# A change to a kernel

A Trainium2 kernel in raw Bass. Each change is traced through the code before it is run; then its result is given, and at the end why.

## The inputs

From the reference program:

~~~python
D_MODEL = 1024
BATCH = 1
SEQ = 256
DEPTH = 2
HEAD_DIM = 64
MIX_WIDTH = D_MODEL
DIFF_WIDTH = MIX_WIDTH // 2
MOBA_WIDTH = MIX_WIDTH - DIFF_WIDTH
DIFF_HEADS = DIFF_WIDTH // (2 * HEAD_DIM)
DIFF_V_DIM = 2 * HEAD_DIM
MOBA_HEADS = MOBA_WIDTH // HEAD_DIM
PROJ_WIDTH = 3 * DIFF_WIDTH + 3 * MOBA_WIDTH
N_BIAS_HEADS = DIFF_HEADS + MOBA_HEADS
D_FF = ((8 * D_MODEL // 3 + 127) // 128) * 128
CONV_WIDTH = 3
DIFF_Q_BLOCK = 128
MOBA_BLOCK = 256
MOBA_TOPK = 3
MOBA_Q_CHUNK = 64
REL_BUCKETS = 32
REL_MAX_EXACT = REL_BUCKETS // 2
REL_MAX_DISTANCE = 1024
NORM_EPS = 1e-6
GRID_W = 64
CTX_LEN = 256
MIX_WIDTH_2 = D_MODEL
A_HEADS = MIX_WIDTH_2 // (2 * HEAD_DIM)
A_WIDTH = A_HEADS * HEAD_DIM
DECAY_LORA = 64
ICLR_LORA = 64
GATE_LORA = 128
B_HEADS = MIX_WIDTH_2 // (2 * HEAD_DIM)
B_KV_HEADS = 2
WINDOW = 128
BLOCK = 128
C_HEADS = MIX_WIDTH_2 // (2 * HEAD_DIM)
NA_KH = 8
NA_KW = 16
NA_QC = 16
NA_KC = 32
D_HEADS = MIX_WIDTH_2 // (2 * HEAD_DIM)
D_KV_HEADS = 2
def setup_inputs(seed=0):
    out = dict(first_inputs(seed))
    for name, value in second_inputs(seed + 1).items():
        if name != "x":
            out[name + "_2"] = value
    return out
def setup_inputs(seed=0):
    import zlib
    import numpy as np
    out = dict(_drawn_inputs(seed))
    spreads = {}
    factors = {'ln_attn_g': 3.881,
     'qk_norm_g': 5.699,
     'diff_subln_g': 6.801,
     'ln_ffn_g': 4.736,
     'conv_b': 4.69,
     'g_post_mix_2': 13.652,
     'g_pre_ff_2': 11.17,
     'g_post_ff_2': 16.459,
     'a_w2_2': 22.273,
     'a_a0_2': 6.065,
     'a_gn_w_2': 24.531,
     'a_gn_b_2': 56.944,
     'b_sink_2': 45.798,
     'c_rpb_2': 10.391,
     'd_q_gain_2': 8.0,
     'd_k_gain_2': 8.0,
     'a_k_k_2': 2.757,
     'a_r_k_2': 4.145}
    for name, (base, spread) in spreads.items():
        noise = np.random.default_rng([zlib.crc32(name.encode()), seed]).standard_normal(out[name].shape)
        drawn = base * np.exp(spread * noise) if base else spread * noise
        out[name] = __import__('jax').numpy.asarray(drawn.astype(out[name].dtype))
    for name, factor in factors.items():
        out[name] = (out[name] * factor).astype(out[name].dtype)
    return out
~~~

## The kernel

This version passes the check below. Parts that the changes do not touch are left out, as marked.

~~~python
import math
from contextlib import ExitStack
import numpy as np
import concourse.bass as bass
from concourse import mybir
F32 = mybir.dt.float32
U8 = mybir.dt.uint8
ALU = mybir.AluOpType
ACT = mybir.ActivationFunctionType
AX_X = mybir.AxisListType.X
P = 128
D = 1024
KT = D // P
SEQ = 256
TT = SEQ // P
DEPTH = 2
HD = 64
REL_BUCKETS = 32
N_BIAS = 12
D_FF = 2816
FT = D_FF // P
# ... lines 22 to 27 stand in the diff
GN_EPS = 64e-5
NEG = -1e30
SCALE = HD ** -0.5
LAMBDA_INIT = [0.8 - 0.6 * math.exp(-0.3 * i) for i in range(DEPTH)]
CH = 64
NCH = 2 * SEQ // CH
DECAY = math.exp(-0.5)
RING = 5
SLOT = 4 * 512
GRID_W, NA_KH, NA_KW = 64, 8, 16
# ... lines 38 to 82 left out
def packed(parts):
    at, where = 0, {}
# ... lines 85 to 88 left out
KEEP, KEEP_AT = packed(constants()[0])
FIRST, FIRST_AT = packed(constants()[1])
MASKS, MASKS_AT = packed(constants()[2])
# ... lines 92 to 102 left out
def first_and_second_block(nc, I, consts, out):
    with ExitStack() as ctx:
        def sb(name, shape, dt=F32):
            return ctx.enter_context(nc.sbuf_tensor(name, shape, dt))
        made = {}
        def sem(name):
            if name not in made:
                made[name] = ctx.enter_context(nc.semaphore(name))
            return made[name]
        ring = sb("ring", [P, RING, SLOT])
# ... lines 113 to 116 left out
        masks = sb("masks", [P, MASKS.shape[1]], U8)
        mod = sb("mod", [P, DEPTH, 6 * KT, 2])
        mod_gain = sb("mod_gain", [P, DEPTH, 2, KT, 2])
        mod_gate = sb("mod_gate", [P, DEPTH, 2, KT, 2])
# ... lines 121 to 130 stand in the diff
        t5_scratch = nc.dram_tensor("t5_scratch", [N_BIAS, 384], F32, kind="Internal").ap()
        def const(name):
            at, n = KEEP_AT[name]
            return keep[:, at:at + n]
        def mask(name):
            at, n = MASKS_AT[name]
            return masks[:, at:at + n]
        ident, head_ones, flip64, ones = const("ident"), const("head_ones"), const("flip64"), const("ones")
        stat_at = [0]
# ... lines 140 to 146 stand in the diff
                self.at = at
            def take(self, *shape):
                n = int(np.prod(shape))
                v = arena[:, self.at:self.at + n]
                self.at += n
                assert self.at <= n_arena, self.at
                if len(shape) == 2:
                    v = v.rearrange("p (a b) -> p a b", a=shape[0])
                elif len(shape) == 3:
                    v = v.rearrange("p (a b c) -> p a b c", a=shape[0], b=shape[1])
                elif len(shape) == 4:
                    v = v.rearrange("p (a b c d) -> p a b c d", a=shape[0], b=shape[1], c=shape[2])
                return v
# ... lines 160 to 166 left out
        def col(name, i=0, n=1):
            if name == "conv_w":
                return pcol[:, 4 + i // P, i % P:i % P + n]
            g, r = param_at[name]
            return pcol[:, g, r + i:r + i + n]
        acc_at, tr_at, sc_at = {}, {}, {}
        fills = [0, 0, 0]
        def stage(key, acc=0, tr=0, sc=0):
            acc_at[key], tr_at[key], sc_at[key] = fills
            fills[0] += acc
            fills[1] += tr
            fills[2] += sc
        acc_full, tr_full, sc_full = sem("acc_full"), sem("tr_full"), sem("sc_full")
# ... lines 180 to 182 left out
        POOLS = {"acc": (banks, acc_full, acc_drained), "tr": (trs, tr_full, tr_drained), "sc": (scs, sc_full, sc_drained)}
        def bank(pool, f):
            return POOLS[pool][0][f % len(POOLS[pool][0])]
        def claim(pe, pool, f):
            b, _, drained = POOLS[pool]
            if f >= len(b):
                pe.wait_ge(drained[f % len(b)], f // len(b))
            return b[f % len(b)]
        def filled(eng, pool, f):
            b, full, _ = POOLS[pool]
            eng.wait_ge(full, f + 1)
            return b[f % len(b)]
        def drain(pool, f):
            _, _, drained = POOLS[pool]
            return drained[f % len(drained)]
        def wait_drained(eng, pool, f):
            _, _, drained = POOLS[pool]
            eng.wait_ge(drained[f % len(drained)], f // len(drained) + 1)
        chunks = []
        release = []
        chunk_at = {}
        partial = [0]
        chunk_read = sem("chunk_read")
        def plan_tok(key, w, kts, f0, blocks):
            chunk_at[key] = len(chunks)
            n = w.shape[1]
            view = w.rearrange("(k p) n -> p k n", p=P)
            for c, tts in enumerate(blocks):
                f0 += len(tts)
                for k0 in range(0, kts, 4):
                    chunks.append(view[:, k0:min(k0 + 4, kts), 512 * c:min(512 * c + 512, n)])
                    if k0 + 4 >= kts:
                        release.append((acc_full, f0))
                    else:
                        partial[0] += 1
                        release.append((chunk_read, partial[0]))
        def plan_feat(key, w, cols, fills_of):
            chunk_at[key] = len(chunks)
            view = w.rearrange("(k p) n -> p k n", p=P)
# ... lines 222 to 243 stand in the diff
            stage(("norm", key), tr=4)
        def pairs(ncols):
            return [(c, min(c + 256, ncols)) for c in range(0, ncols, 256)]
        for l in range(DEPTH):
            plan_norm(("attn", l))
            stage(("qkv", l), acc=12, tr=8)
            plan_tok(("qkv", l), I["w_in"][l], KT, acc_at[("qkv", l)], [LAT] * 6)
            stage(("att1", l), acc=32, tr=16, sc=16)
            stage(("yT1", l), tr=4)
# ... lines 253 to 262 stand in the diff
            return [acc_at[key] + min(i + 2, n) for i in range(0, n, 2)]
        plan_norm(("mix", 0, 1))
        plan_norm(("mix", 0, 0))
        stage("projA", acc=AT)
        plan_feat("projA", I["w_in_even_2"][0][:, 0:A_IN], pairs(A_IN), pair_fills("projA", AT))
        stage("projB", acc=8, tr=8)
        plan_tok("projB", I["w_in_even_2"][0][:, A_IN:A_IN + 768], KT, acc_at["projB"], [ALL] * 2)
# ... lines 270 to 276 stand in the diff
                stage(("chunk", d, s), acc=28, tr=3)
        stage("rwkv_out", acc=8, tr=8)
        stage("post_mix0", acc=4 + 8)
# ... lines 280 to 304 left out
        r1 = Region()
        t5_bias = r1.take(N_BIAS, SEQ)
        xn = r1.take(TT, D)
        at1 = r1.at
        hT = r1.take(KT, SEQ)
# ... lines 310 to 315 left out
        y1 = r1.take(TT, D)
        yT1 = r1.take(KT, SEQ)
        r1b = Region(at1 + KT * SEQ)
# ... lines 319 to 325 stand in the diff
        lrow = r0.take(520)
        lprod = r0.take(2 * DEPTH * HD)
        lsum = r0.take(8)
# ... lines 329 to 335 stand in the diff
        norm_ss = norm_ms = norm_rs = stats(2 * 16)
        norm_summed, norm_mean, norm_rstd, norm_xn = (
            sem("norm_summed"), sem("norm_mean"), sem("norm_rstd"), sem("norm_xn"))
        dve_chain = sem("dve_chain")
# ... lines 340 to 344 left out
        def norm_act(act, key, src, ready):
            n = norm_n[key]
            ready(act)
            if n:
                act.wait_ge(tr_full, tr_at[("norm", [k for k in norm_n if norm_n[k] == n - 1][0])] + 4)
# ... lines 350 to 352 left out
        def norm_pool(pool, key):
            n = norm_n[key]
            pool.wait_ge(norm_mean, n + 1)
            pool.tensor_tensor(norm_rs[:, 2 * n:2 * n + 2], norm_ms[:, 2 * n:2 * n + 2], half[:, 0:2],
                               ALU.pow).then_inc(norm_rstd, 1)
        def norm_dve(dve, key, src, ready, gain, shift, dst):
# ... lines 359 to 367 left out
            for g in range(4):
                f = tr_at[("norm", key)] + g
                ps = filled(dve, "tr", f)
                for i in range(2):
                    kt = 2 * g + i
# ... lines 373 to 375 left out
        def norm_pe(pe, key):
            n = norm_n[key]
            for g in range(4):
                f = tr_at[("norm", key)] + g
                ps = claim(pe, "tr", f)
                for i in range(2):
                    for tt in range(TT):
                        if g == 0 and i == 0:
                            pe.wait_ge(norm_xn, 2 * n + tt + 1)
                        kt = 2 * g + i
# ... lines 386 to 422 left out
        class Attention:
# ... lines 424 to 446 left out
            def turn(self, pe, u):
                pe.wait_ge(att_comb, self.base + u + 1)
                b = self.blocks(u)
                for i in range(self.tr[u + 1] - self.tr[u]):
                    ps = claim(pe, "tr", self.tr[u] + i)
                    for n, (m, kb) in enumerate(b[4 * i:4 * i + 4]):
                        ins = pe.transpose(ps[:, n * P:(n + 1) * P], self.prob[:, u % 2, m, kb * P:(kb + 1) * P], ident)
                    ins.then_inc(tr_full, 1)
# ... lines 455 to 564 left out
        def setup_act_dma(act):
# ... lines 566 to 572 left out
            for g, group in enumerate(PARAM_GROUPS):
                r = 0
                for name, n in group:
                    src = I[name]
                    letters = "abcd"[:len(src.shape)]
                    flat = src.rearrange(" ".join(letters) + " -> (" + " ".join(letters) + ")") if len(letters) > 1 else src
                    if name in HALF_ROWS:
                        for hd in range(2):
                            act.dma_start(prow[r:r + n, g, hd * HD:(hd + 1) * HD],
                                          flat.rearrange("(n c) -> n c", c=HD)).then_inc(params_landed, 16)
# ... lines 583 to 590 left out
        def setup_pool(pool):
            pool.memset(prow[:, :, :], 0.0).then_inc(params_cleared, 1)
            pool.memset(half[:, :], -0.5).then_inc(half_set, 1)
            pool.wait_ge(half_set, 1)
        def setup_pe(pe):
            pe.wait_ge(keep_landed, 32)
            pe.wait_ge(params_landed, 16 * n_param_dmas)
            for i in range(2):
                f = tr_at["params"] + i
                ps = claim(pe, "tr", f)
# ... lines 601 to 606 stand in the diff
            pe.wait_ge(rows_landed, 48)
            pe.wait_ge(first_landed, 16)
            f = acc_at["t5"]
            pe.matmul(claim(pe, "acc", f)[0:N_BIAS, 0:384], relb[0:REL_BUCKETS, :], first_const("bucket_hot")[0:REL_BUCKETS, :],
                      start=True, stop=True).then_inc(acc_full, 1)
            pe.wait_ge(t5_landed, 16)
            for i in range(N_BIAS // 2):
                ps = claim(pe, "acc", f + 1 + i)
                pe.matmul(ps[:, :], first_const("flip"), hankel[:, 2 * i:2 * i + 2, :], start=True, stop=True).then_inc(acc_full, 1)
        def setup_dve(dve):
            dve.wait_ge(keep_landed, 32)
            dve.tensor_copy(masks[:, :], mask_rows[:, :]).then_inc(masks_set, 1)
            for i in range(2):
                f = tr_at["params"] + i
# ... lines 621 to 626 stand in the diff
            link(dve, dve.tensor_tensor(prods, lam[:, :, 0, :], lam[:, :, 1, :], ALU.mult))
            dve.tensor_reduce(lsum[0:1, 0:4], prods, AX_X, ALU.add).then_inc(lam_prod, 1)
            dve.wait_ge(lam_exp, 1)
# ... lines 630 to 634 left out
            dve.tensor_copy(bcast[:, :], ps[:, 0:10]).then_inc(bcast_set, 1)
            dve.wait_ge(bcast_set, 1)
            dve.tensor_scalar(neg_sink[:, :], bcast[:, 2:10], -1.0, None, ALU.mult).then_inc(drain("acc", acc_at["bcast"]), 1)
            f = acc_at["t5"]
            dve.tensor_copy(t5_vec[0:N_BIAS, :], filled(dve, "acc", f)[0:N_BIAS, 0:384]).then_inc(drain("acc", f), 1)
            for i in range(N_BIAS // 2):
                ps = filled(dve, "acc", f + 1 + i)
# ... lines 642 to 651 stand in the diff
            act.dma_start(t5_scratch, t5_vec[0:N_BIAS, :]).then_inc(t5_stored, 16)
            act.wait_ge(t5_stored, 16)
# ... lines 654 to 700 stand in the diff
                                         ALU.add, ALU.mult)
                dve.tensor_tensor(mod_gate[:, l, w], gate, col(post, KT * l, KT).unsqueeze(2).broadcast_to([P, KT, 2]),
                                  ALU.mult).then_inc(mod_ready, 1)
        QK = {0: 0, 1: 1, 3: 2, 4: 3}
        PREV = {1: 0, 2: 1, 4: 3, 5: 4}
        qk_squared, qk_mean, qk_rstd = sem("qk_squared"), sem("qk_mean"), sem("qk_rstd")
        qk_ss = qk_ms = qk_rs = stats(8 * 8)
        def qkv_pe(pe, l):
            norm_wait(pe, ("attn", l))
            g = chunk_at[("qkv", l)]
            for cb in range(6):
                f = acc_at[("qkv", l)] + 2 * cb
                for k0 in (0, 4):
                    w = landed(pe, g)
                    g += 1
                    for tt in range(TT):
# ... lines 717 to 720 left out
                        if k0:
                            ins.then_inc(acc_full, 1)
                    if k0 == 0:
                        ins.then_inc(chunk_read, 1)
# ... lines 725 to 737 left out
        def qkv_act(act, l):
            for cb in range(6):
# ... lines 740 to 749 left out
                if cb in PREV and QK[PREV[cb]] % 2 == 1:
                    for tt in range(TT):
                        t, ps, dst = qk_turned(act, l, 2 * QK[PREV[cb]] + tt)
# ... lines 753 to 758 left out
        def qkv_dve(dve, l):
            for cb in range(6):
# ... lines 761 to 777 left out
                if cb in PREV and QK[PREV[cb]] % 2 == 0:
                    for tt in range(TT):
                        t, ps, dst = qk_turned(dve, l, 2 * QK[PREV[cb]] + tt)
# ... lines 781 to 825 left out
        def yT1_pe(pe, l, att):
# ... lines 827 to 829 left out
            for g in range(4):
                f = tr_at[("yT1", l)] + g
                ps = claim(pe, "tr", f)
                for i in range(2):
                    for tt in range(TT):
                        kt = 2 * g + i
                        ins = pe.transpose(ps[:, i * SEQ + tt * P:i * SEQ + (tt + 1) * P], y1[:, tt, kt * P:(kt + 1) * P], ident)
                ins.then_inc(tr_full, 1)
        def yT1_dve(dve, l):
            for g in range(4):
                f = tr_at[("yT1", l)] + g
                ps = filled(dve, "tr", f)
                dst = yT1[:, 2 * g:2 * g + 2, :].rearrange("p a b -> p (a b)")
# ... lines 843 to 851 left out
        def add_dve(dve, f0):
            for hf in range(2):
                for tt in range(TT):
# ... lines 855 to 857 left out
                    dve.tensor_tensor(x, x, ps[:, :], ALU.add).then_inc(drain("acc", f), 1)
        conv_scaled, conv_done, act_done, g_done = sem("conv_scaled"), sem("conv_done"), sem("act_done"), sem("g_done")
# ... lines 860 to 874 stand in the diff
            for i in range(FT + 1):
                n = FT * l + i
                if i < FT:
# ... lines 878 to 880 left out
                    for s in range(2):
                        act.activation(conv[:, i % 2, s, :], ps[:, s * SEQ:(s + 1) * SEQ], ACT.Identity,
                                       bias=col("conv_b", l * 2 * FT + s * FT + i), scale=conv_col(l, 2, i, s)).then_inc(conv_scaled, 1)
                if i >= 1:
                    wait_drained(act, "acc", acc_at[("up1", l)] + i - 1)
                    act.activation(act_g[:, (i - 1) % 2, :], conv[:, (i - 1) % 2, 0, :], ACT.Silu).then_inc(act_done, 1)
        def up1_dve(dve, l):
            for i in range(FT):
                f = acc_at[("up1", l)] + i
                dve.wait_ge(conv_scaled, 2 * (FT * l + i) + 2)
                ps = bank("acc", f)
                for j, back in ((1, 1), (0, 2)):
                    for s in range(2):
                        c = conv[:, i % 2, s, back:SEQ]
                        ins = dve.scalar_tensor_tensor(c, ps[:, s * SEQ:(s + 1) * SEQ - back], conv_col(l, j, i, s), c, ALU.mult, ALU.add)
# ... lines 896 to 901 stand in the diff
                pool.tensor_tensor(gT[:, i, :], act_g[:, i % 2, :], conv[:, i % 2, 1, :], ALU.mult).then_inc(g_done, 1)
        def down1_pe(pe, l):
            pe.wait_ge(g_done, FT * (l + 1))
# ... lines 905 to 922 left out
        r3 = Region(0)
        kk = r3.take(4, S2)
        kd_sum = r3.take(4, S2)
# ... lines 926 to 929 left out
        r3 = Region(at_rwkv)
        lc = r3.take(4, S2)
        kka = r3.take(4, S2)
# ... lines 933 to 940 left out
        nq = r3.take(4, 4, P)
        xi = r3.take(4, P)
        xiT = r3.take(4, P)
        yi = r3.take(4, P)
# ... lines 945 to 951 stand in the diff
        y_st = yT[:, 0:4, :].rearrange("p j (c v) -> p j c v", c=NCH)
        def tail(at):
            r = Region(at)
            return r.take(4, D), r.take(2, D), r.take(2, KT, P), r.at
        o_mix0, gate_mix0, diag_mix0, _ = tail(at2)
# ... lines 957 to 962 left out
        ctx_landed, lora_landed, g2_landed = sem("ctx_landed"), sem("lora_landed"), sem("g2_landed")
        near_landed = sem("near_landed")
# ... lines 965 to 969 left out
        shift_mid_set, shift_scaled, lora_in = sem("shift_mid_set"), sem("shift_scaled"), sem("lora_in")
# ... lines 971 to 1024 left out
        def dup_heads(ps, n=2):
# ... lines 1026 to 1066 left out
        def yTB_pe(pe):
            for key in ("attBl", "attBc"):
                for u in (6, 7):
                    wait_drained(pe, "sc", sc_at[key] + u)
            for tt in ALL:
# ... lines 1072 to 1075 left out
                ins.then_inc(tr_full, 1)
        def yTB_act(act):
            for tt in ALL:
# ... lines 1079 to 1122 stand in the diff
                pe.wait_ge(lora_in, 1)
            s = slice(d * 64, d * 64 + 64)
            for j in range(4):
                for i, x in enumerate((pA[s, 12, :], pA[s, 13, :])):
                    ps = claim(pe, "acc", acc_at[("prep", d)] + 2 * j + i)
                    pe.matmul(ps[:, :], lora[s, i, j * P:(j + 1) * P], x, start=True, stop=True).then_inc(acc_full, 1)
        def prep_act(act, d):
            if d:
                act.wait_ge(acc_full, acc_at[("chunk", 0, NCH - 1)] + 28)
            for j in range(4):
                if j >= 2:
                    act.wait_ge(prep_done, 4 * d + j - 1)
                for i, (x, b) in enumerate(((sig, "a_w0_2"), (iclr, "a_a0_2"))):
                    f = acc_at[("prep", d)] + 2 * j + i
                    act.activation(x[:, j % 2, :], filled(act, "acc", f)[:, :], ACT.Sigmoid, bias=col(b, 4 * d + j)).then_inc(drain("acc", f), 1)
            if d:
                act.dma_start(g2, I["a_g2_2"][0]).then_inc(g2_landed, 16)
            act.wait_ge(cum_done, d + 1)
            act.activation(f_step[:, :], l_step[:, :], ACT.Exp, scale=-DECAY).then_inc(decay_ready, 1)
        def prep_dve(dve, d):
            edge = const("scan_edge")
# ... lines 1144 to 1150 stand in the diff
                x = lc[:, j, :]
                if d == 0:
                    dve.tensor_tensor_scan(x, edge[:, 0:S2], sig[:, j % 2, :], 0.0, ALU.mult, ALU.add)
# ... lines 1154 to 1173 left out
        pe_exp, ar_done, bk_done, bd_done = sem("pe_exp"), sem("ar_done"), sem("bk_done"), sem("bd_done")
        xi_set = sem("xi_set")
# ... lines 1176 to 1310 left out
        def chunk_dve(dve, d, s):
# ... lines 1312 to 1328 left out
            wide = lambda lev, i: mask(f"{names[i]}{lev}").unsqueeze(1).broadcast_to([P, 2, P])
# ... lines 1330 to 1333 left out
            for lev in range(6):
                for g in range(2):
# ... lines 1336 to 1338 left out
                    if lev == 0:
                        dve.copy_predicated(xi[:, jj, :], wide(0, 0), two(ps, 0))
                        wait_drained(dve, "acc", F["nq"] + g)
# ... lines 1342 to 1362 left out
            else:
                ins = dve.tensor_tensor(y, y, ps, ALU.add)
            ins.then_inc(drain("acc", F["y"]), 1)
# ... lines 1366 to 1379 stand in the diff
            squares = lc[:, :, :].rearrange("p j (c v) -> p (j c) v", v=CH)
            for j in range(4):
                dve.scalar_tensor_tensor(kd_sum[:, j, :], rr[:, j, :], col("a_r_k_2", j), kd_sum[:, j, :], ALU.mult, ALU.mult).then_inc(bonus_in, 1)
# ... lines 1383 to 1387 left out
            dve.tensor_scalar(gn_var[:, :], gn_sq[:, :], 1.0 / HD, GN_EPS, ALU.mult, ALU.add).then_inc(gn_var_ready, 1)
            dve.wait_ge(gn_rstd, 1)
            dve.tensor_tensor(y_all, y_all, wide(gn_rs[:, :]), ALU.mult).then_inc(y_normed, 1)
            for j in range(4):
# ... lines 1392 to 1395 left out
                dve.tensor_tensor(lc[:, j, :], filled(dve, "acc", f)[:, :], vf[:, j, :], ALU.mult).then_inc(drain("acc", f), 1)
# ... lines 1397 to 1399 left out
                dve.tensor_tensor(a, a, filled(dve, "acc", f + 1)[:, :], ALU.mult).then_inc(drain("acc", f + 1), 1)
# ... lines 1401 to 1416 left out
        def rwkv_out_act(act):
            for j in range(4):
                for i in range(2):
                    f = tr_at["rwkv_out"] + 2 * j + i
                    ps = filled(act, "tr", f)[0:CH, :].rearrange("p (c x) -> p c x", c=4)
                    for hd in range(2):
                        h = slice(hd * HD, hd * HD + HD)
                        dst = yT[h, j, i * SEQ:(i + 1) * SEQ].rearrange("p (c t) -> p c t", c=4)
# ... lines 1425 to 1473 left out
                        dve.tensor_copy(self.o[:, t, hf * 512:(hf + 1) * 512], bank("acc", f)[:, :]).then_inc(drain("acc", f), 1)
# ... lines 1475 to 1527 left out
        o_mix1, gate_mix1, diag_mix1, _ = tail(at2)
        def near_dma(act):
# ... lines 1530 to 1534 left out
            for qt in range(2):
                for i in range(2):
                    r = 2 * qt + i
                    for h in range(8):
                        src = bass.AP(tensor=rpb.tensor, offset=(h * nd + NA_KH - 1 - r) * nc_ + NA_KW - 1 - (GRID_W - 1),
# ... lines 1540 to 1630 left out
        def yT2_pe(pe):
# ... lines 1632 to 1634 left out
            for g in range(4):
                f = tr_at["yT1_2"] + g
                ps = claim(pe, "tr", f)
                for i in range(2):
                    for tt in range(TT):
                        kt = 2 * g + i
# ... lines 1641 to 1659 left out
        def mod_norms(l, w):
            out = []
            for s in ((1, 0) if (l, w) != (1, 1) else (0,)):
# ... lines 1663 to 1666 left out
                at = SEQ if s == 0 and (l, w) != (1, 1) else 0
# ... lines 1668 to 1670 left out
        out_stored = sem("out_stored")
# ... lines 1672 to 1680 left out
        def mix_lhs(y):
            return lambda kt, tt: y[:, kt, tt * P:(tt + 1) * P]
        block = ctx.enter_context(nc.Block())
        @block.sync
# ... lines 1685 to 1694 stand in the diff
        @block.gpsimd
        def _(pool):
            setup_pool(pool)
# ... lines 1698 to 1722 left out
            for key, *_ in mod_norms(1, 1):
                norm_pool(pool, key)
            ff1.pool_rstd(pool)
# ... lines 1726 to 1737 stand in the diff
            for key, src, ready, *_ in mod_norms(0, 0):
                norm_act(act, key, src, ready)
            projA_act(act)
# ... lines 1741 to 1744 left out
            act.dma_start(lora[:, 0, :], I["a_w2_2"][0].rearrange("d l c -> (d l) c")).then_inc(lora_landed, 16)
            act.dma_start(lora[:, 1, :], I["a_a2_2"][0].rearrange("d l c -> (d l) c")).then_inc(lora_landed, 16)
# ... lines 1747 to 1768 left out
            ff1.scalar(act)
        @block.tensor
# ... lines 1771 to 1780 stand in the diff
                norm_pe(pe, ("ffn", l))
                up1_pe(pe, l)
# ... lines 1783 to 1800 left out
            for tt in (2, 3):
                wait_drained(pe, "tr", tr_at["yTB"] + tt)
# ... lines 1803 to 1829 left out
            tok_gemm(pe, "ff2_1", ff1.f0, FT2, [LAT] * 2, mix_lhs(hid))
        @block.vector
# ... lines 1832 to 1841 stand in the diff
                norm_dve(dve, ("ffn", l), h_lat, stream_ready(l, "ffn"), lambda kt: col("ln_ffn_g", KT * l + kt), None, hT)
                up1_dve(dve, l)
                add_dve(dve, acc_at[("down1", l)])
            dve.wait_ge(mod_ready, 2 * DEPTH)
# ... lines 1846 to 1878 left out
def kernel(**inputs):
# ... lines 1880 to 1888 left out
    for name, a in (("const_keep", KEEP), ("const_first", FIRST), ("const_masks", MASKS)):
        arrays[name] = a
        consts.append(nc.dram_tensor(name, a.shape, mybir.dt.from_np(a.dtype), kind="ExternalInput").ap())
# ... lines 1892 to 1895 left out
~~~

## The check

Each version is built for the chip and then run in the instruction-level simulator with its race detector on. The run must end, and the outputs must be finite and agree with the reference within bounds. A version can fail by a data race, a semaphore race, a deadlock, NaN or inf, wrong values, a read of memory that it has not written, or a refusal by the build. The simulator fills memory that was never written with NaN and refuses most reads of bytes that still belong to an earlier tile. The race detector takes semaphore waits and drains, with what follows from them, as order. Queue order serves between TensorE's matmuls and transposes, except in the row-tile case below; on another engine it does not order a compute instruction's write after an earlier compute instruction's read, whatever the distance. It also counts as data races, when nothing orders them, two engines on one PSUM bank and 32-partition quadrant, reads included; two matmuls from different row tiles of one tiling mode into one bank and quadrant; and two Pool instructions in which different Q7 cores both read or both write the same 16 partitions, the cores being counted from each operand's start partition. A wait on an engine's compute instruction covers its earlier compute instructions. Most reads of SBUF or PSUM bytes last written under another tensor's name are refused, padding included.

## Change 1, to the kernel above

~~~diff
--- before.py
+++ after.py
@@ -22,6 +22,7 @@
 D_FF2 = 4096
 FT2 = D_FF2 // P
 CONV = 3
+N_ADA = 6 * D // 256
 A_IN = 1920
 AT = A_IN // P
 EPS = 1e-6
@@ -121,10 +122,10 @@
         silu_c = sb("silu_c", [P, KT, 2])
         bcast = sb("bcast", [P, 10])
         neg_sink = sb("neg_sink", [P, 8])
-        stat = sb("stat", [P, 1250])
-        n_arena = 32520
+        stat = sb("stat", [P, 1320])
+        n_arena = 32418
         arena = sb("arena", [P, n_arena])
-        half = sb("half", [P, 8])
+        half = sb("half", [P, 4 * NCH])
         banks = [ctx.enter_context(nc.psum_tensor(f"acc{i}", [P, 512], F32)) for i in range(4)]
         trs = [ctx.enter_context(nc.psum_tensor(f"tr{i}", [P, 512], F32)) for i in range(2)]
         scs = [ctx.enter_context(nc.psum_tensor(f"sc{i}", [P, 512], F32)) for i in range(2)]
@@ -140,7 +141,7 @@
         def stats(n):
             at = stat_at[0]
             stat_at[0] += n
-            assert stat_at[0] <= 1250
+            assert stat_at[0] <= 1320
             return stat[:, at:at + n]
         class Region:
             def __init__(self, at=0):
@@ -222,22 +223,43 @@
             for (c0, c1), f in zip(cols, fills_of):
                 chunks.append(view[:, :, c0:c1])
                 release.append((acc_full, f))
+        up_chunk, ada_chunk = {}, {}
+        def ada_after(i):
+            spare = N_ADA - FT
+            return [i] if i < FT - spare else [FT - spare + 2 * (i - FT + spare) + b for b in range(2)]
+        def plan_up(l):
+            up = I["w_up"][l].rearrange("(k p) (s n) -> p k s n", p=P, s=2)
+            ada = I["w_ada_2"][l].rearrange("(k p) n -> p k n", p=P)
+            for i in range(FT):
+                up_chunk[l, i] = len(chunks)
+                chunks.append(up[:, :, :, i * P:(i + 1) * P])
+                release.append((acc_full, acc_at[("up1", l)] + i + 1))
+                for c in ada_after(i):
+                    ada_chunk[l, c] = len(chunks)
+                    chunks.append(ada[:, :, 256 * c:256 * c + 256])
+                    release.append((sc_full, sc_at[("up1", l)] + c + 1))
+        def is_up(g):
+            return len(chunks[g].shape) == 4
         def slot(g):
+            if is_up(g):
+                return ring[:, g % RING, :].rearrange("p (k s n) -> p k s n", k=KT, s=2)
             k, n = chunks[g].shape[1], chunks[g].shape[2]
             return ring[:, g % RING, 0:k * n].rearrange("p (k n) -> p k n", k=k)
         weights_landed = [sem(f"weights_landed{i}") for i in range(RING)]
         def landed(pe, g):
-            pe.wait_ge(weights_landed[g % RING], 16 * (g // RING + 1))
+            dmas = sum(2 if is_up(c) else 1 for c in range(g % RING, g + 1, RING))
+            pe.wait_ge(weights_landed[g % RING], 16 * dmas)
             return slot(g)
+        def load(sp, g):
+            dst, src = slot(g), chunks[g]
+            for d, s in [(dst[:, :, s, :], src[:, :, s, :]) for s in range(2)] if is_up(g) else [(dst, src)]:
+                sp.dma_start(d, s).then_inc(weights_landed[g % RING], 16)
         LAT = [0, 1]
         ALL = [0, 1, 2, 3]
         LATS = [2, 3]
         stage("params", tr=2)
         stage("bcast", acc=1)
         stage("t5", acc=1 + N_BIAS // 2)
-        for l in range(DEPTH):
-            stage(("ada", l), acc=12, tr=12)
-            plan_tok(("ada", l), I["w_ada_2"][l], KT, acc_at[("ada", l)], [[0]] * 12)
         norm_n = {}
         def plan_norm(key):
             norm_n[key] = len(norm_n)
@@ -253,10 +275,8 @@
             stage(("out1", l), acc=4)
             plan_tok(("out1", l), I["w_out"][l], KT, acc_at[("out1", l)], [LAT] * 2)
             plan_norm(("ffn", l))
-            stage(("up1", l), acc=FT)
-            plan_feat(("up1", l), I["w_up"][l],
-                      [(o + 256 * c, o + 256 * c + 256) for c in range(FT // 2) for o in (0, D_FF)],
-                      [acc_at[("up1", l)] + 2 * c + 2 for c in range(FT // 2) for _ in range(2)])
+            stage(("up1", l), acc=FT, sc=N_ADA)
+            plan_up(l)
             stage(("down1", l), acc=4)
             plan_tok(("down1", l), I["w_down"][l], FT, acc_at[("down1", l)], [LAT] * 2)
         def pair_fills(key, n):
@@ -270,7 +290,7 @@
         stage("attBl", acc=16, tr=16, sc=8)
         stage("attBc", acc=16, tr=8, sc=8)
         stage("yTB", tr=4)
-        stage("kk", acc=4)
+        stage("kk", acc=1, tr=4)
         for d in range(2):
             stage(("prep", d), acc=8)
             for s in range(NCH):
@@ -319,7 +339,7 @@
         gT = r1b.take(FT, SEQ)
         conv = r1b.take(2, 2, SEQ)
         act_g = r1b.take(2, SEQ)
-        r0 = Region(at1)
+        r0 = Region(max(r1.at, r1b.at))
         prow = r0.take(len(PARAM_GROUPS), P)
         first = r0.take(FIRST.shape[1])
         mask_rows = r0.take(MASKS.shape[1])
@@ -329,7 +349,6 @@
         relb = r0.take(N_BIAS)
         t5_vec = r0.take(384)
         hankel = r0.take(N_BIAS, SEQ)
-        mod_row = r0.take(2, 512)
         def first_const(name):
             at, n = FIRST_AT[name]
             return first[:, at:at + n]
@@ -601,6 +620,7 @@
                 for n, g in enumerate(range(4 * i, min(4 * i + 4, len(PARAM_GROUPS)))):
                     ins = pe.transpose(ps[:, n * P:(n + 1) * P], prow[:, g, :], ident)
                 ins.then_inc(tr_full, 1)
+        def setup_bias_pe(pe):
             pe.wait_ge(bcast_row, 2)
             f = acc_at["bcast"]
             pe.matmul(claim(pe, "acc", f)[:, 0:10], ones[0:1, :], lprod[0:1, 0:10], start=True, stop=True).then_inc(acc_full, 1)
@@ -621,6 +641,7 @@
                 ps = filled(dve, "tr", f)
                 n = min(4, len(PARAM_GROUPS) - 4 * i)
                 dve.tensor_copy(pcol[:, 4 * i:4 * i + n, :], ps[:, 0:n * P].rearrange("p (a b) -> p a b", a=n)).then_inc(drain("tr", f), 1)
+        def setup_bias_dve(dve):
             dve.wait_ge(rows_landed, 48)
             lam = lrow[0:1, 0:512].rearrange("p (a two c) -> p a two c", a=4, two=2)
             prods = lprod[0:1, 0:256].rearrange("p (a c) -> p a c", a=4)
@@ -642,10 +663,9 @@
                 dve.tensor_tensor(t5_bias[:, 2 * i:2 * i + 2, :], ps[:, :].rearrange("p (a b) -> p a b", a=2),
                                   first_const("causal").unsqueeze(1).broadcast_to([P, 2, SEQ]), ALU.add)\
                    .then_inc(drain("acc", f + 1 + i), 1)
-        def setup_act(act):
+        def setup_bias_act(act):
             act.wait_ge(lam_prod, 1)
             act.activation(lsum[0:1, 4:8], lsum[0:1, 0:4], ACT.Exp).then_inc(lam_exp, 1)
-            wait_drained(act, "tr", tr_at["params"])
             act.activation(silu_c[:, :, 0], col("c_2", 0, KT), ACT.Silu)
             act.activation(silu_c[:, :, 1], col("c_ctx_2", 0, KT), ACT.Silu).then_inc(silu_ready, 1)
             wait_drained(act, "acc", acc_at["t5"])
@@ -654,47 +674,27 @@
             act.dma_start(hankel[:, :, :], bass.AP(tensor=t5_scratch.tensor, offset=0, ap=[[1, P], [384, N_BIAS], [1, SEQ]]))\
                .then_inc(t5_landed, 16)
         mod_ready = sem("mod_ready")
-        def ada_pe(pe, l):
-            if l == 0:
+        def ada_pe(pe, l, i):
+            if l == 0 and i == 0:
                 pe.wait_ge(silu_ready, 1)
-            def turn(c):
-                wait_drained(pe, "acc", acc_at[("ada", l)] + c)
-                f = tr_at[("ada", l)] + c
-                ps = claim(pe, "tr", f)
-                for i in range(4):
-                    ins = pe.transpose(ps[:, 2 * i:2 * i + 2], mod_row[0:2, c % 2, i * P:(i + 1) * P], ident[0:2, 0:2])
-                ins.then_inc(tr_full, 1)
-            g = chunk_at[("ada", l)]
-            for c in range(12):
-                f = acc_at[("ada", l)] + c
-                ps = claim(pe, "acc", f)
-                for k in range(KT):
-                    if k % 4 == 0:
-                        w = landed(pe, g)
-                        g += 1
-                    ins = pe.matmul(ps[0:2, :], silu_c[:, k, :], w[:, k % 4, :], start=(k == 0), stop=(k == KT - 1))
-                    if k == 3:
-                        ins.then_inc(chunk_read, 1)
-                ins.then_inc(acc_full, 1)
-                if c >= 1:
-                    turn(c - 1)
-            turn(11)
-        def ada_act(act, l):
-            for c in range(12):
-                f = acc_at[("ada", l)] + c
-                if 12 * l + c >= 2:
-                    act.wait_ge(tr_full, tr_at[("ada", (12 * l + c - 2) // 12)] + (12 * l + c - 2) % 12 + 1)
-                act.wait_ge(acc_full, f + 1)
-                act.activation(mod_row[0:2, c % 2, :], bank("acc", f)[0:2, :], ACT.Copy).then_inc(drain("acc", f), 1)
-        def ada_dve(dve, l):
-            for c in range(12):
-                f = tr_at[("ada", l)] + c
-                ps = filled(dve, "tr", f)
-                ins = dve.tensor_tensor(mod[:, l, 4 * c:4 * c + 4, :], ps[:, 0:8].rearrange("p (a b) -> p a b", a=4),
-                                        col("b_ada_2", 48 * l + 4 * c, 4).unsqueeze(2).broadcast_to([P, 4, 2]), ALU.add)
-                ins.then_inc(drain("tr", f), 1)
-            wait_drained(dve, "tr", tr_at[("ada", l)] + 11)
-            wait_drained(dve, "tr", tr_at[("ada", l)] + 10)
+            for c in ada_after(i):
+                w = landed(pe, ada_chunk[l, c])
+                ps = claim(pe, "sc", sc_at[("up1", l)] + c)
+                for n in range(2):
+                    for k in range(KT):
+                        ins = pe.matmul(ps[:, 2 * n:2 * n + 2], w[:, k, n * P:(n + 1) * P], silu_c[:, k, :],
+                                        start=(k == 0), stop=(k == KT - 1))
+                ins.then_inc(sc_full, 1)
+        def ada_dve(dve, l, i):
+            for c in ada_after(i):
+                f = sc_at[("up1", l)] + c
+                ps = filled(dve, "sc", f)
+                dve.tensor_tensor(mod[:, l, 2 * c:2 * c + 2, :], ps[:, 0:4].rearrange("p (a b) -> p a b", a=2),
+                                  col("b_ada_2", 6 * KT * l + 2 * c, 2).unsqueeze(2).broadcast_to([P, 2, 2]), ALU.add)\
+                   .then_inc(drain("sc", f), 1)
+        def ada_gains(dve, l):
+            for c in (N_ADA - 2, N_ADA - 1):
+                wait_drained(dve, "sc", sc_at[("up1", l)] + c)
             for w, (pre, post) in enumerate([("g_pre_mix_2", "g_post_mix_2"), ("g_pre_ff_2", "g_post_ff_2")]):
                 scale, gate = mod[:, l, (3 * w + 1) * KT:(3 * w + 2) * KT, :], mod[:, l, (3 * w + 2) * KT:(3 * w + 3) * KT, :]
                 dve.scalar_tensor_tensor(mod_gain[:, l, w], scale, 1.0, col(pre, KT * l, KT).unsqueeze(2).broadcast_to([P, KT, 2]),
@@ -860,15 +860,15 @@
         def up1_pe(pe, l):
             norm_wait(pe, ("ffn", l))
             for i in range(FT):
-                if i % 2 == 0:
-                    w = [landed(pe, chunk_at[("up1", l)] + i + s) for s in range(2)]
+                w = landed(pe, up_chunk[l, i])
                 f = acc_at[("up1", l)] + i
                 ps = claim(pe, "acc", f)
                 for s in range(2):
                     for kt in range(KT):
-                        ins = pe.matmul(ps[:, s * SEQ:(s + 1) * SEQ], w[s][:, kt, (i % 2) * P:(i % 2 + 1) * P], hT[:, kt, :],
+                        ins = pe.matmul(ps[:, s * SEQ:(s + 1) * SEQ], w[:, kt, s, :], hT[:, kt, :],
                                         start=(kt == 0), stop=(kt == KT - 1))
                 ins.then_inc(acc_full, 1)
+                ada_pe(pe, l, i)
         def conv_col(l, j, i, s):
             return col("conv_w", (l * CONV + j) * 2 * FT + s * FT + i)
         def up1_act(act, l):
@@ -896,6 +896,8 @@
                     if j:
                         link(dve, ins)
                 ins.then_inc(drain("acc", f), 1)
+                ada_dve(dve, l, i)
+            ada_gains(dve, l)
         def up1_pool(pool, l):
             for i in range(FT):
                 pool.wait_ge(act_done, FT * l + i + 1)
@@ -945,7 +947,7 @@
         g_sb = r3.take(4, CH)
         u_sb = r3.take(4, CH)
         state = r3.take(2, 4, CH)
-        s_tmp = r3.take(4, CH)
+        s_tmp = g_sb
         sig = nq[:, 0:2, :, :].rearrange("p a b c -> p a (b c)")
         iclr = nq[:, 2:4, :, :].rearrange("p a b c -> p a (b c)")
         g2 = pA[:, 12, :]
@@ -1079,44 +1081,55 @@
                 f = tr_at["yTB"] + tt
                 act.activation(yT[:, 4:8, tt * P:(tt + 1) * P], filled(act, "tr", f)[:, :].rearrange("p (a b) -> p a b", a=4),
                                ACT.Copy).then_inc(drain("tr", f), 1)
-        kk_squared, kk_clear, kk_rn, kk_done = sem("kk_squared"), sem("kk_clear"), sem("kk_rn"), sem("kk_done")
+        kk_squared, kk_rn, kk_wide, kk_done = sem("kk_squared"), sem("kk_rn"), sem("kk_wide"), sem("kk_done")
         bd_cleared = sem("bd_cleared")
         cum_done, decay_ready, prep_done = sem("cum_done"), sem("decay_ready"), sem("prep_done")
         l_mid, l_end, l_step, f_step = stats(4 * NCH), stats(4 * NCH), stats(4 * NCH), stats(4 * NCH)
+        kk_ss, kk_rs = stats(4 * 8), stats(4 * 8)
         by_chunk = lambda v: v.rearrange("p (j c) -> p j c", j=4)
         ORDER = [list(range(NCH)), [3, 2, 1, 0, 7, 6, 5, 4]]
         def kk_dve(dve):
             projA_wait(dve)
             for j in range(4):
                 dve.tensor_scalar(kk[:, j, :], kf[:, j, :], col("a_k_k_2", j), None, ALU.mult).then_inc(kk_done, 1)
+            f = acc_at["kk"]
+            dve.tensor_scalar(kk_ss[:, :], filled(dve, "acc", f)[:, 0:32], 1e-24, None, ALU.max).then_inc(drain("acc", f), 1)
+            dve.wait_ge(kk_rn, 1)
+            dve.tensor_copy(lc[:, :, :].rearrange("p a (b e) -> p (a b) e", e=HD), kk_rs[:, :].unsqueeze(2).broadcast_to([P, 32, HD]))\
+               .then_inc(kk_wide, 1)
             for j in range(4):
-                f = acc_at["kk"] + j
-                dve.tensor_scalar(kd_sum[:, j, :], filled(dve, "acc", f)[:, :], 1e-24, None, ALU.max).then_inc(drain("acc", f), 1)
-            for j in range(4):
-                dve.wait_ge(kk_rn, j + 1)
+                f = tr_at["kk"] + j
+                ps = filled(dve, "tr", f)
                 if j == 0:
                     dve.wait_ge(kk_done, 4)
-                dve.tensor_tensor(kk[:, j, :], kk[:, j, :], kd_sum[:, j, :], ALU.mult).then_inc(kk_done, 1)
+                dve.tensor_tensor(kk[:, j, :], kk[:, j, :], ps[:, :], ALU.mult).then_inc(drain("tr", f), 1)
         def kk_act(act):
             for j in range(4):
                 act.wait_ge(kk_done, j + 1)
                 act.activation(lc[:, j, :], kk[:, j, :], ACT.Square).then_inc(kk_squared, 1)
         def kk_pe(pe):
+            f = acc_at["kk"]
+            ps = claim(pe, "acc", f)
             for j in range(4):
-                f = acc_at["kk"] + j
                 pe.wait_ge(kk_squared, j + 1)
-                ps = claim(pe, "acc", f)
-                pe.matmul(ps[:, :], head_ones, lc[:, j, :], start=True, stop=True).then_inc(acc_full, 1)
+                for tt in ALL:
+                    c = 8 * tt + 2 * j
+                    ins = pe.matmul(ps[:, c:c + 2], lc[:, j, tt * P:(tt + 1) * P], head_ones[:, 0:P:HD], start=True, stop=True)
+            ins.then_inc(acc_full, 1)
+            pe.wait_ge(kk_wide, 1)
+            wide = lc[:, :, :].rearrange("p a b -> p (a b)")
+            for j in range(4):
+                ps = claim(pe, "tr", tr_at["kk"] + j)
+                for tt in ALL:
+                    c = 8 * tt + 2 * j
+                    ins = pe.transpose(ps[:, tt * P:(tt + 1) * P], wide[:, c * HD:(c + 2) * HD], ident)
+                ins.then_inc(tr_full, 1)
         def kk_pool(pool):
-            pool.wait_ge(tr_full, tr_at["yTB"] + 4)
-            pool.memset(kka[:, :, :], -0.5).then_inc(kk_clear, 1)
+            wait_drained(pool, "acc", acc_at["kk"])
+            pool.tensor_tensor(kk_rs[:, :], kk_ss[:, :], half[:, :], ALU.pow).then_inc(kk_rn, 1)
             for x in (ar_bd[:, :, :, :], bh_bd[:, :, :], kh_bd[:, :, :]):
                 pool.memset(x, 0.0).then_inc(bd_cleared, 1)
-            pool.wait_ge(kk_clear, 1)
             pool.wait_ge(bd_cleared, 3)
-            for j in range(4):
-                wait_drained(pool, "acc", acc_at["kk"] + j)
-                pool.tensor_tensor(kd_sum[:, j, :], kd_sum[:, j, :], kka[:, j, :], ALU.pow).then_inc(kk_rn, 1)
         def prep_pe(pe, d):
             if d == 0:
                 pe.wait_ge(lora_landed, 32)
@@ -1144,7 +1157,8 @@
             if d:
                 dve.wait_ge(bk_done, 4 * NCH)
             if d == 0:
-                dve.wait_ge(kk_done, 8)
+                for j in (2, 3):
+                    wait_drained(dve, "tr", tr_at["kk"] + j)
             for j in range(4):
                 for i in range(2):
                     wait_drained(dve, "acc", acc_at[("prep", d)] + 2 * j + i)
@@ -1366,14 +1380,10 @@
         gn_sum, gn_mean, gn_sq, gn_var, gn_rs = (stats(4 * NCH) for _ in range(5))
         gn_var_ready, gn_rstd, y_normed, bonus_in = sem("gn_var_ready"), sem("gn_rstd"), sem("y_normed"), sem("bonus_in")
         y_all = y_st.rearrange("p j c v -> p (j c) v")
-        half32 = nq[:, 0, 0, 0:32]
-        half_cleared = sem("half_cleared")
         def rwkv_out_pool(pool):
             pool.wait_ge(acc_full, acc_at[("chunk", 1, NCH - 1)] + 28)
-            pool.memset(half32, -0.5).then_inc(half_cleared, 1)
-            pool.wait_ge(half_cleared, 1)
             pool.wait_ge(gn_var_ready, 1)
-            pool.tensor_tensor(gn_rs[:, :], gn_var[:, :], half32, ALU.pow).then_inc(gn_rstd, 1)
+            pool.tensor_tensor(gn_rs[:, :], gn_var[:, :], half[:, :], ALU.pow).then_inc(gn_rstd, 1)
         def rwkv_out_dve(dve):
             wait_drained(dve, "acc", chunk_fills(1, NCH - 1)["y"])
             wide = lambda v: v.unsqueeze(2).broadcast_to([P, 4 * NCH, CH])
@@ -1685,10 +1695,10 @@
         def _(sp):
             sp.dma_start(h_lat[:, :, :], I["x"][0].rearrange("(t p) d -> p t d", p=P)).then_inc(x_landed, 16)
             sp.dma_start(h_ctx[:, :, :], I["ctx_2"][0].rearrange("(t p) d -> p t d", p=P)).then_inc(ctx_landed, 16)
-            for g, src in enumerate(chunks):
+            for g in range(len(chunks)):
                 if g >= RING:
                     sp.wait_ge(*release[g - RING])
-                sp.dma_start(slot(g), src).then_inc(weights_landed[g % RING], 16)
+                load(sp, g)
             ff1.updated(sp)
             sp.dma_start(out.rearrange("(t p) d -> p t d", p=P), h_lat[:, :, :]).then_inc(out_stored, 16)
             sp.wait_ge(out_stored, 16)
@@ -1726,12 +1736,11 @@
         @block.scalar
         def _(act):
             setup_act_dma(act)
-            setup_act(act)
-            for l in range(DEPTH):
-                ada_act(act, l)
             for l in range(DEPTH):
                 norm_act(act, ("attn", l), h_lat, stream_ready(l, "attn"))
                 qkv_act(act, l)
+                if l == 0:
+                    setup_bias_act(act)
                 att[("att1", l)].scalar(act, subnorm_act(act, l, att[("att1", l)]))
                 norm_act(act, ("ffn", l), h_lat, stream_ready(l, "ffn"))
                 up1_act(act, l)
@@ -1771,10 +1780,10 @@
         def _(pe):
             setup_pe(pe)
             for l in range(DEPTH):
-                ada_pe(pe, l)
-            for l in range(DEPTH):
                 norm_pe(pe, ("attn", l))
                 qkv_pe(pe, l)
+                if l == 0:
+                    setup_bias_pe(pe)
                 att[("att1", l)].tensor(pe)
                 yT1_pe(pe, l, att[("att1", l)])
                 out1_pe(pe, l)
@@ -1832,10 +1841,10 @@
         def _(dve):
             setup_dve(dve)
             for l in range(DEPTH):
-                ada_dve(dve, l)
-            for l in range(DEPTH):
                 norm_dve(dve, ("attn", l), h_lat, stream_ready(l, "attn"), lambda kt: col("ln_attn_g", KT * l + kt), None, hT)
                 qkv_dve(dve, l)
+                if l == 0:
+                    setup_bias_dve(dve)
                 att[("att1", l)].vector(dve, subnorm_dve(dve, l, att[("att1", l)]))
                 yT1_dve(dve, l)
                 add_dve(dve, acc_at[("out1", l)])
~~~

### Trace

1. Hunks in order.
- `N_ADA` = 24. `stat` grows 1250 to 1320, `n_arena` shrinks 32520 to 32418, `half` goes [P,8] to [P,32].
- `plan_up` interleaves w_up and w_ada_2 chunks in the ring. `slot`, `landed` and `load` handle two-DMA chunks.
- The `("ada", l)` stages go. `("up1", l)` gains sc=24. "kk" goes from acc=4 to acc=1, tr=4.
- `r0` moves to `max(r1.at, r1b.at)`, and `mod_row` goes.
- `setup_pe`, `setup_dve` and `setup_act` are split. The bias parts (bcast, t5, silu) now run after `qkv_*` of layer 0 on PE, DVE and ACT.
- `ada_pe` and `ada_dve` run inside `up1_*` on the sc banks, with a new `ada_gains`.
- `s_tmp` aliases `g_sb`.
- The kk norm is rewritten, and `rwkv_out_pool` uses `half`.
- The sync loop uses `load`. The engine programs are reordered.

2. Space. In words per partition, stat is +70, half +24 and arena -102, a net of -8. The new `kk_ss` and `kk_rs` take 64 stat columns, against 70 added. The total in SBUF does not grow. Whether `r0` fits its arena depends on left-out region lines.

3. Chunk indices. `spare = 24 - 22 = 2`. `ada_after(0)` = [0] and `ada_after(19)` = [19]. `ada_after(20)` = [20, 21] and `ada_after(21)` = [22, 23]. All 24 chunks appear once, in order. Each is 8*256 = 2048 elements, equal to SLOT, and an up chunk is 8*2*128 = 2048 too. The PE reads up chunk i and then its ada chunks, in the order they are appended.

4. Can `landed` pass early with two DMAs on one semaphore? For slot g % 5 the sum counts 2 per up chunk and 1 otherwise, through g itself. Later loads into that slot wait on `release[g - RING]`, which follows the PE's read of the earlier chunk and therefore its full landing. The required value is the full total for the slot, so no later increment can fill it in.

5. Ada matmuls. lhsT is `w[:, k, n*P:(n+1)*P]` at 128x128, rhs is `silu_c[:, k, :]` at [128,2], and the output is [128,2] at columns 2n. Group n=1 starts only after group n=0 has stopped. Its first-matmul flag clears written bits and keeps data, as the Trainium skill's PSUM page states, so columns 0:2 survive. The DVE reads columns 0:4, all of them written.

6. Now the moved setup on the tensor queue. The fill numbers come from the order of `stage` calls: `stage("params", tr=2)`, `stage("bcast", acc=1)`, `stage("t5", acc=1 + N_BIAS // 2)`. These give bcast fill 0 and t5 fills 1 to 7. With the ada stages gone, `plan_norm` adds only tr, and the next acc stage is `stage(("qkv", l), acc=12, tr=8)`. So acc_at[("qkv", 0)] = 8, and its fills are 8 to 19.

7. In what order does the PE produce those fills? The new program is `setup_pe(pe)`, `norm_pe`, `qkv_pe(pe, 0)`, then `setup_bias_pe(pe)`. `setup_pe` now ends after the params transposes, which are tr fills 0 and 1. The first acc fills issued are therefore 8 and 9, while 0 to 7 come after `qkv_pe`. The diff does not move the stage calls to match.

8. Run the claim. `claim(pe, "acc", 8)` has 8 >= 4, so it waits `drained[0] >= 8 // 4 = 2`. That count needs fills 0 and 4 drained. Fill 0 is drained by the `neg_sink` instruction, `.then_inc(drain("acc", acc_at["bcast"]), 1)`, and fill 4 by the t5_bias add at i=2. Both now sit in `setup_bias_dve`. The DVE cannot drain fill 0 before the PE fills it in `setup_bias_pe`, which is behind the blocked claim on the PE's own queue.

9. The claim line of `qkv_pe` is among left-out lines 717 to 720. Does the finding depend on it? The printed lines already have `f = acc_at[("qkv", l)] + 2 * cb` and `ins.then_inc(acc_full, 1)`. Consider the consumer side: a wait for fill 8 through `filled` is `acc_full >= 9`. If PE claims were absent, the counter would rise 1 to 12 over qkv, so fills 16 to 19 (waiting for 17 to 20) could not be seen as full until the bias fills ran.

10. The same follows from the ring. `plan_tok` gives releases `(acc_full, f0)` with f0 = 10, 12, ..., 20 for the qkv column blocks. Chunk 1 of qkv is released at acc_full >= 10, while the PE has produced only 2 after cb=0. Chunk 6 (cb=3, first half) reuses its slot and waits for that 10. Cb 0 to 2 yield only 6 fills. The PE, if it gets to cb=3, waits in `landed` for chunk 6, sync waits for 10, and no bias fill can be issued. That closes a second cycle on printed lines alone: 6 < 10 for ever. The hang does not rest on the hidden claim.

11. Could the bias fills break the cycle from another queue? Only the PE increments `acc_full`, and its bias matmuls follow `qkv_pe` in program order. No other engine adds to `acc_drained` for fills 0 and 4. The cycle stands on every schedule.

12. Does something earlier fail? The params transposes use tr fills 0 and 1, and the attn norm uses tr 2 to 5, in production order. `half[:, 0:2]` is written by the memset and awaited through `half_set`. The norm gain in `pcol` is now read sooner after its copy. The lines that would order it (359 to 367) are left out, so no race is claimed there.

13. Remaining places, all after the hang. In kk, the PE writes 32 columns of one bank, two per matmul: c = 8*tt + 2*j covers 0 to 31 once. The transposes take `wide[:, c*64:(c+2)*64]`, matching `kk_rs` columns c and c+1. Pool `pow` works on SBUF operands only, with `half` at 32 columns. `lc` is rewritten by the DVE after the squares' matmuls, through acc_full, the max, and kk_rn. The uses of `s_tmp` against `g_sb` are left out.

14. Weighing. The fill numbers of bcast and t5 precede those of layer 0's qkv, while their instructions now follow it on the PE. The expected first failure is a stop in layer 0's qkv, with the PE waiting either on acc_drained[0] or on a weight chunk whose release needs acc_full 10. It is certain on any schedule and precedes the kk and rwkv code. The forecast is a deadlock.

Verdict before the run: it deadlocks (chance of passing: 3 in 100).

### Result

The version deadlocked.

~~~text
DeadlockException: Deadlock detected!
simulate(): machine quiescent with 64 timeline(s) still parked — deadlock:
  core 0 I-1175: parked on SemWait { wait: SyncWait { sync_type: semaphore, id: 100, ant_name: Some("acc_full"), wait_mode: sem_ge_imm, wait_value: Some(9), wait_reg: None }, receive_overhead_ns: 8 }
  core 0 I-11766: parked on SemWait { wait: SyncWait { sync_type: semaphore, id: 142, ant_name: Some("qk_squared"), wait_mode: sem_ge_imm, wait_value: Some(1), wait_reg: None }, receive_overhead_ns: 7 }
[cut]
~~~

## Trying a fix

Steps 6 to 8 found it. The message's `acc_full` 9 is the wait for fill 8, which layer 0's qkv takes first; `qk_squared` 1 likely waits behind it. The rest is cut. The bcast and t5 stages must follow that qkv stage, matching the PE's order.

~~~diff
--- before.py
+++ after.py
@@ -259,6 +259,4 @@
         LATS = [2, 3]
         stage("params", tr=2)
-        stage("bcast", acc=1)
-        stage("t5", acc=1 + N_BIAS // 2)
         norm_n = {}
         def plan_norm(key):
@@ -271,4 +269,7 @@
             stage(("qkv", l), acc=12, tr=8)
             plan_tok(("qkv", l), I["w_in"][l], KT, acc_at[("qkv", l)], [LAT] * 6)
+            if l == 0:
+                stage("bcast", acc=1)
+                stage("t5", acc=1 + N_BIAS // 2)
             stage(("att1", l), acc=32, tr=16, sc=16)
             stage(("yT1", l), tr=4)
~~~

Layer 0's qkv takes acc fills 0 to 11, bcast 12 and t5 13 to 19, in the PE's order, and the qkv releases become 2 to 12. Attention still starts at 20, so later numbers and all space totals stay. The risk is a fault hidden until now: the early read of `pcol` or `t5_bias` on the vector queue, `s_tmp` sharing `g_sb` with left-out lines, or the rewritten kk norm. Chance of passing: 77 in 100.

The patched version passed the check.

The run confirms that the two moved stage calls close the deadlock and that none of the risks in the forecast fails this check; the patched version was not run on a chip. The patch cures the fault: the numbers now follow the PE's issue order, no wait is added, and no part of the change is given up. The cause marks `qk_squared` as likely, since its waiter is in left-out lines.

## Why change 1 failed

The rule comes from the code: `stage` hands out fill numbers in call order and `filled` waits for a running count, so within each pool the fill numbers must follow the PE's issue order. Before the change `setup_pe` issued the bcast and t5 fills ahead of every `qkv_pe`, as the stage calls do, and that kept these lines safe. A chip would hang too (not run): the Trainium skill's page on debugging hangs lists unsatisfiable semaphore waits as a cause.

The trace in hindsight. The cause named is the real one. Steps 6 to 8 decided it, and step 10 made it independent of left-out lines. Step 1 is false in saying that `setup_act` is split: it becomes `setup_bias_act` as a whole, less one wait. Step 9 is false in saying that without the claims "the counter would rise 1 to 12 over qkv": as step 10 shows, the ring would hold the PE at cb=3 at the latest, with the counter at 6 at most, so not even fill 8, waiting for 9, could be seen as full. Step 11 is false in "No other engine adds to `acc_drained` for fills 0 and 4": the DVE does, in `setup_bias_dve`, as step 8 said. Step 8 rested on the left-out claim. The result settles that `acc_full` never reached 9; it does not show which of the two cycles stopped the PE first. The trace named no second fault, and the patched version shows none of its later doubts failing.

To carry over. When a block of work moves along an engine's queue in a kernel that numbers PSUM fills by plan calls, check that the plan calls of each pool still stand in the order in which the PE issues the fills, and compare each first wait and ring release with the fills the PE can have issued by then.
